# A change to a kernel

A Trainium2 kernel in Tile. Each change is traced through the code before it is run; then its result is given, and at the end why.

## The inputs

From the reference program:

~~~python
D_MODEL = 1024
BATCH = 1
SEQ = 1024
DEPTH = 1
EXPAND = 2
D_MIX = EXPAND * D_MODEL
HEAD_DIM = 64
D_SSD = D_MIX // 2
D_SB = D_MIX - D_SSD
N_SSD_HEADS = D_SSD // HEAD_DIM
N_SB_HEADS = D_SB // HEAD_DIM
SSD_GROUPS = 2
SSD_STATE = 128
CONV_WIDTH = 4
D_CONV = D_SSD + 2 * SSD_GROUPS * SSD_STATE
SSD_CHUNK = 128
SB_BLOCK = 128
D_FF = -(-8 * D_MODEL // (3 * 256)) * 256
N_MOD = 6
EPS = 1e-6
IN_SPLITS = [int(s) for s in np.cumsum([D_SSD, D_CONV, N_SSD_HEADS, D_SB, D_SB])]
D_IN_PROJ = IN_SPLITS[-1] + D_SB
kernel_name = "hymba_ssd_stickbreaking_adaln_block"
_drawn_inputs = setup_inputs
def setup_inputs(seed: int = 0) -> dict:
    key = jax.random.key(seed)
    ks = jax.random.split(key, 24)
    f32 = jnp.float32
    nrm = lambda k, shape, s: jax.random.normal(k, shape, f32) * s
    dt0 = jnp.exp(jax.random.uniform(ks[8], (DEPTH, N_SSD_HEADS), f32,
                                     float(np.log(1e-3)), float(np.log(1e-1))))
    dt_bias = dt0 + jnp.log(-jnp.expm1(-dt0))
    return {
        "x": nrm(ks[0], (BATCH, SEQ, D_MODEL), 1.0),
        "c": nrm(ks[1], (BATCH, D_MODEL), 1.0),
        "w_ada": nrm(ks[2], (DEPTH, D_MODEL, N_MOD * D_MODEL), 0.5 * D_MODEL ** -0.5),
        "b_ada": nrm(ks[3], (DEPTH, N_MOD * D_MODEL), 0.01),
        "norm1_w": 1.0 + nrm(ks[4], (DEPTH, D_MODEL), 0.02),
        "w_in": nrm(ks[5], (DEPTH, D_MODEL, D_IN_PROJ), D_MODEL ** -0.5),
        "conv_w": nrm(ks[6], (DEPTH, CONV_WIDTH, D_CONV), CONV_WIDTH ** -0.5),
        "conv_b": nrm(ks[7], (DEPTH, D_CONV), 0.01),
        "dt_bias": dt_bias,
        "a_log": jnp.log(jax.random.uniform(ks[9], (DEPTH, N_SSD_HEADS), f32, 1.0, 16.0)),
        "d_skip": 1.0 + nrm(ks[10], (DEPTH, N_SSD_HEADS), 0.02),
        "ssd_norm_w": 1.0 + nrm(ks[11], (DEPTH, D_SSD), 0.02),
        "q_norm_w": 1.0 + nrm(ks[12], (DEPTH, HEAD_DIM), 0.02),
        "k_norm_w": 1.0 + nrm(ks[13], (DEPTH, HEAD_DIM), 0.02),
        "w_out": nrm(ks[14], (DEPTH, D_MIX, D_MODEL), D_MIX ** -0.5),
        "norm2_w": 1.0 + nrm(ks[15], (DEPTH, D_MODEL), 0.02),
        "w_gate": nrm(ks[16], (DEPTH, D_MODEL, D_FF), D_MODEL ** -0.5),
        "w_up": nrm(ks[17], (DEPTH, D_MODEL, D_FF), D_MODEL ** -0.5),
        "w_down": nrm(ks[18], (DEPTH, D_FF, D_MODEL), D_FF ** -0.5),
    }
def setup_inputs(seed=0):
    import zlib
    import numpy as np
    out = dict(_drawn_inputs(seed))
    spreads = {}
    factors = {'b_ada': 4.602,
     'norm1_w': 8.0,
     'conv_b': 47.218,
     'd_skip': 64.0,
     'ssd_norm_w': 24.376,
     'q_norm_w': 8.0,
     'k_norm_w': 8.0,
     'norm2_w': 8.0}
    for name, (base, spread) in spreads.items():
        noise = np.random.default_rng([zlib.crc32(name.encode()), seed]).standard_normal(out[name].shape)
        drawn = base * np.exp(spread * noise) if base else spread * noise
        out[name] = __import__('jax').numpy.asarray(drawn.astype(out[name].dtype))
    for name, factor in factors.items():
        out[name] = (out[name] * factor).astype(out[name].dtype)
    return out
~~~

## The kernel

This version passes the check below. Parts that the changes do not touch are left out, as marked.

~~~python
from contextlib import ExitStack
import concourse.bass as bass
import concourse.tile as tile
from concourse import mybir
from concourse.masks import make_identity
F32 = mybir.dt.float32
F32R = mybir.dt.float32r
I32 = mybir.dt.int32
AF = mybir.ActivationFunctionType
ALU = mybir.AluOpType
PSUM = bass.MemoryType.PSUM
DRAM = bass.MemoryType.DRAM
P = 128
S = 1024
D = 1024
KT = D // P
TB = S // P
H = 16
HD = 64
# ... lines 20 to 24 left out
def build(tc, t, dbg=None, stop=None):
    nc = tc.nc
    dbg = dbg or {}
    dma = nc.sync.dma_start
    st = ExitStack()
    def mm(out, lhsT, rhs, start, stop):
        nc.tensor.matmul(out, lhsT, rhs, start=start, stop=stop)
    def mm3(out, sh, sl, mh, ml, start, stop):
        mm(out, sh, mh, start, False)
        mm(out, sh, ml, False, False)
        mm(out, sl, mh, False, stop)
    def f32(ap):
        return ap.bitcast(F32)
    def lo_of(lo, src, hi):
        nc.vector.tensor_tensor(out=lo, in0=src, in1=f32(hi), op=ALU.subtract)
    x_d = t["x"][0]
    w_ada = t["w_ada"][0]
    w_in = t["w_in"][0]
    w_out = t["w_out"][0]
    w_gate, w_up, w_down = t["w_gate"][0], t["w_up"][0], t["w_down"][0]
    def kview(w, c0, n):
        return w[:, c0:c0 + n].rearrange("(k p) c -> p k c", p=P)
    const = st.enter_context(tc.tile_pool(name="const", bufs=1))
# ... lines 48 to 56 stand in the diff
    nc.gpsimd.memset(ones, 1.0)
    tri = const.tile([P, P], F32, name="tri")
    nc.gpsimd.affine_select(out=tri, in_=ones, compare_op=ALU.is_ge, fill=0.0, base=0,
                            pattern=[[1, P]], channel_multiplier=-1)
    sfx = const.tile([P, P], F32, name="sfx")
    nc.gpsimd.affine_select(out=sfx, in_=ones, compare_op=ALU.is_ge, fill=0.0, base=-1,
                            pattern=[[-1, P]], channel_multiplier=1)
    cols0 = const.tile([P, 80], F32, name="cols0")
    cols1 = const.tile([P, 62], F32, name="cols1")
    badaT = cols0[:, 8:56]
    n1T, n2T, ssdnT = cols0[:, 56:64], cols0[:, 64:72], cols0[:, 72:80]
    convw, convb = cols1[:, 0:48], cols1[:, 48:60]
    qnw, knw = cols1[:, 60:61], cols1[:, 61:62]
    cond = const.tile([P, KT], F32, name="cond")
    modT = const.tile([P, 32], F32, name="modT")
    sc2 = const.tile([P, KT], F32, name="sc2")
    sh2 = modT[:, 8:16]
    tiny = st.enter_context(tc.tile_pool(name="tiny", bufs=2))
    def rsqrt(n, src, scale, tag):
        v = tiny.tile([P, n], F32, tag=tag + "v", name="rs_v")
        y = tiny.tile([P, n], F32, tag=tag + "y", name="rs_y")
        u = tiny.tile([P, n], F32, tag=tag + "u", name="rs_u")
        nc.vector.tensor_scalar(out=v, in0=src, scalar1=scale, scalar2=EPS, op0=ALU.mult, op1=ALU.add)
        nc.vector.tensor_scalar(out=y.bitcast(I32), in0=v.bitcast(I32), scalar1=-0.5,
                                scalar2=RSQRT_MAGIC, op0=ALU.mult, op1=ALU.add)
        for _ in range(3):
            nc.vector.tensor_tensor(out=u, in0=y, in1=y, op=ALU.mult)
            nc.vector.scalar_tensor_tensor(out=u, in0=u, scalar=-0.5, in1=v, op0=ALU.mult, op1=ALU.mult)
            nc.vector.scalar_tensor_tensor(out=y, in0=u, scalar=1.5, in1=y, op0=ALU.add, op1=ALU.mult)
        return y
    apool = st.enter_context(tc.tile_pool(name="apool", bufs=16))
    def page(name):
        return apool.tile([P, S], F32R, tag="page", name=name)
    hh = [page(f"hh{k}") for k in range(KT)]
    hl = [page(f"hl{k}") for k in range(KT)]
    xw = ExitStack()
    xwp = xw.enter_context(tc.tile_pool(name="xwp", bufs=3))
    psx = xw.enter_context(tc.tile_pool(name="psx", bufs=4, space=PSUM))
    xw_tiles = {}
    def load_x_weights(g, b):
        fb = [4 * g, 4 * g + 1, 4 * g + 2, 4 * g + 3, 8 + g, 10 + g][b]
        c0 = D + fb * P
        raw = xwp.tile([P, KT, P], F32, tag="xraw", bufs=2, name="xraw")
        hi = xwp.tile([P, KT, P], F32R, tag="xhi", name="xhi")
        lo = xwp.tile([P, KT, P], F32R, tag="xlo", name="xlo")
        dma(out=raw, in_=kview(w_in, c0, P))
        for k2 in range(0, KT, 4):
            s = slice(k2, k2 + 4)
            nc.scalar.copy(hi[:, s], raw[:, s])
            lo_of(lo[:, s], raw[:, s], hi[:, s])
        xw_tiles[g, b] = (hi, lo, fb)
    with tc.tile_pool(name="start", bufs=1) as sp, tc.tile_pool(name="ps0", bufs=1, space=PSUM) as ps0:
        rows0 = sp.tile([80, P], F32, name="rows0")
        dma(out=rows0[0:8, :], in_=t["c"][0].rearrange("(r p) -> r p", p=P))
        dma(out=rows0[8:56, :], in_=t["b_ada"][0].rearrange("(r p) -> r p", p=P))
        dma(out=rows0[56:64, :], in_=t["norm1_w"][0].rearrange("(r p) -> r p", p=P))
        dma(out=rows0[64:72, :], in_=t["norm2_w"][0].rearrange("(r p) -> r p", p=P))
        dma(out=rows0[72:80, :], in_=t["ssd_norm_w"][0].rearrange("(r p) -> r p", p=P))
# ... lines 115 to 127 left out
        dma(out=rows1[0:48, :], in_=t["conv_w"][0].rearrange("j (r p) -> (j r) p", p=P))
        dma(out=rows1[48:60, :], in_=t["conv_b"][0].rearrange("(r p) -> r p", p=P))
# ... lines 130 to 132 left out
        for rows, n, cols in ((rows0, 80, cols0), (rows1, 62, cols1)):
            pt = ps0.tile([P, 512], F32, tag="tr", bufs=2, name="pt")
            nc.tensor.transpose(out=pt[:, :n], in_=rows, identity=ident[:n, :n])
            nc.vector.tensor_copy(cols, pt[:, :n])
        nc.vector.tensor_scalar(out=qnw, in0=qnw, scalar1=HD ** -0.5, scalar2=None, op0=ALU.mult)
        nc.scalar.activation(cond, cols0[:, 0:8], AF.Sigmoid)
        nc.vector.tensor_tensor(out=cond, in0=cond, in1=cols0[:, 0:8], op=ALU.mult)
        ssq = sp.tile([P, TB], F32, name="ssq")
        for i in range(0, TB, 2):
            for ii in (i, i + 1):
                junk = sp.tile([P, D], F32, tag="junk", name="junk")
                nc.scalar.activation(junk, xt[ii], AF.Square, accum_out=ssq[:, ii:ii + 1])
            r = rsqrt(2, ssq[:, i:i + 2], 1.0 / D, "n1")
            for ii in (i, i + 1):
# ... lines 147 to 161 stand in the diff
            nc.vector.scalar_tensor_tensor(out=scc, in0=pc[:, 2:4], scalar=1.0,
                                           in1=badaT[:, 8 + 2 * j:10 + 2 * j], op0=ALU.add, op1=ALU.add)
            nc.vector.tensor_tensor(out=scc, in0=scc, in1=n1T[:, 2 * j:2 * j + 2], op=ALU.mult)
            for kk in range(2):
                k = 2 * j + kk
                for half in range(2):
                    pt = ps0.tile([P, 512], F32, tag="tr", bufs=2, name="pt")
                    for i in range(4):
                        nc.tensor.transpose(out=pt[:, i * P:(i + 1) * P],
                                            in_=xt[4 * half + i][:, k * P:(k + 1) * P], identity=ident)
# ... lines 172 to 178 stand in the diff
            dma(out=dbg["hT"][0, k], in_=f32(hh[k]))
            dma(out=dbg["hT"][1, k], in_=f32(hl[k]))
    if stop == "hT":
        xw.close(); st.close(); return
    def x_matmuls(g, bs):
        res = {}
        for b in bs:
            for half in range(2):
                res[b, half] = psx.tile([P, 512], F32, tag="px", name="px")
        def one(b, half, k):
            hi, lo, _ = xw_tiles[g, b]
            s = slice(half * 512, half * 512 + 512)
            mm3(res[b, half], hi[:, k], lo[:, k], hh[k][:, s], hl[k][:, s], k == 0, k == KT - 1)
# ... lines 192 to 201 left out
    def x_block(g, bs):
        res = x_matmuls(g, bs)
        for b in bs:
            fb = xw_tiles[g, b][2]
            u = xwp.tile([P, S + 3], F32, tag="xu", bufs=2, name="xu")
            nc.gpsimd.memset(u[:, 0:3], 0.0)
            for half in range(2):
                nc.scalar.copy(u[:, 3 + 512 * half:515 + 512 * half], res[b, half])
            v = xwp.tile([P, S], F32, tag="xv", bufs=2, name="xv")
            nc.gpsimd.tensor_scalar(out=v, in0=u[:, 0:S], scalar1=convw[:, fb:fb + 1],
                                    scalar2=convb[:, fb:fb + 1], op0=ALU.mult, op1=ALU.add)
            for j in range(1, 4):
                nc.vector.scalar_tensor_tensor(out=v, in0=u[:, j:j + S], scalar=convw[:, 12 * j + fb:12 * j + fb + 1],
                                               in1=v, op0=ALU.mult, op1=ALU.add)
            sg = xwp.tile([P, S], F32, tag="xsg", bufs=1, name="xsg")
            nc.scalar.activation(sg, v, AF.Sigmoid)
# ... lines 218 to 260 stand in the diff
    dtw = dtt.tile([P, KT, H], F32, name="dtw")
    dma(out=dtw, in_=kview(w_in, 2560, H))
    dtw2 = dtt.tile([P, KT, 2 * H], F32R, name="dtw2")
    nc.scalar.copy(dtw2[:, :, 0:H], dtw)
    lo_of(dtw2[:, :, H:], dtw, dtw2[:, :, 0:H])
    dtu = dtt.tile([2 * H, S], F32, name="dtu")
    for half in range(2):
        s = slice(half * 512, half * 512 + 512)
        pu = ps("pu")
        for k in range(KT):
            mm(pu[0:2 * H, :], dtw2[:, k], hh[k][:, s], k == 0, False)
            mm(pu[0:2 * H, :], dtw2[:, k], hl[k][:, s], False, k == KT - 1)
        nc.scalar.copy(dtu[:, s], pu[0:2 * H, :])
# ... lines 274 to 280 left out
        dma(out=bc16[:, i], in_=t[n].broadcast_to([P, H]))
# ... lines 282 to 285 left out
        nc.scalar.activation(a, x, AF.Sigmoid, scale=-1.0)
# ... lines 287 to 314 left out
    mm(pcs[:, 0:CH], tri, adt, True, True)
    mm(pcs[:, CH:2 * CH], sfx, adt, True, True)
    mm(pcs[:, 2 * CH:3 * CH], ones, adt, True, True)
    cs = dtp.tile([P, CH], F32, name="cs")
    nc.vector.tensor_copy(cs, pcs[:, 0:CH])
    ex3 = dtp.tile([P, 3 * CH], F32, name="ex3")
    pos_exp(ex3, pcs[:, 0:3 * CH], 3 * CH, "x")
    ecs, edec, etot = ex3[:, 0:CH], ex3[:, CH:2 * CH], ex3[:, 2 * CH:]
    ptc = ps("ptc")
    nc.tensor.transpose(out=ptc[:, 0:CH], in_=cs, identity=ident)
    csT = dtt.tile([P, CH], F32, name="csT")
    nc.scalar.copy(csT, ptc[:, 0:CH])
# ... lines 327 to 333 stand in the diff
        for k in range(KT):
            raw = zp.tile([P, 512], F32, tag="zraw", bufs=3, name="zraw")
            w = zp.tile([P, 2, 512], F32R, tag="zw", bufs=8, name="zw")
            dma(out=raw, in_=w_in[k * P:(k + 1) * P, g * 512:(g + 1) * 512])
            nc.scalar.copy(w[:, 0], raw)
            lo_of(w[:, 1], raw, w[:, 0])
            res.append(w)
        return res
    def h8(ap):
        return ap.rearrange("p (h d) -> p h d", d=HD)
    def hb(col):
        return col.unsqueeze(2).to_broadcast([P, 8, HD])
    def ssd_group(g):
        zw = load_z_weights(g)
        prev = None
        for c in range(TB):
            tok = slice(c * P, (c + 1) * P)
            hc = slice(c * H + g * 8, c * H + g * 8 + 8)
            xc = sq.tile([P, 6, P], F32, tag="xc", bufs=2, name="xc")
            dma(out=xc, in_=xbc_s[g, :, :, tok].rearrange("b p t -> p b t"))
            BT, CT = xc[:, 4], xc[:, 5]
            pt = ps("pt")
            nc.tensor.transpose(out=pt[:, 0:P], in_=BT, identity=ident)
            mm(pt[:, P:2 * P], BT, CT, True, True)
            btok = sq.tile([P, P], F32, tag="btok", name="btok")
            nc.scalar.copy(btok, pt[:, 0:P])
            scT = sq.tile([P, P], F32, tag="scT", name="scT")
            nc.vector.tensor_tensor(out=scT, in0=pt[:, P:2 * P], in1=tri, op=ALU.mult)
            px = ps("px_t")
            for i in range(4):
# ... lines 364 to 370 stand in the diff
            if prev is not None:
                pyo = ps("pyo")
                mm(pyo, CT, prev, True, True)
                yo = sq.tile([P, 512], F32, tag="yo", bufs=1, name="yo")
                nc.vector.tensor_tensor(out=h8(yo), in0=h8(pyo), in1=hb(ecs[:, hc]), op=ALU.mult)
                nc.vector.tensor_tensor(out=yy, in0=yy, in1=yo, op=ALU.add)
            if c + 1 < TB:
                pst = ps("pst")
                mm(pst, btok, xdd, True, True)
                new = sq.tile([P, 512], F32, tag="state", name="state")
                if prev is None:
                    nc.scalar.copy(new, pst)
                else:
                    nc.vector.tensor_tensor(out=h8(new), in0=h8(prev), in1=hb(etot[:, hc]), op=ALU.mult)
                    nc.vector.tensor_tensor(out=new, in0=new, in1=pst, op=ALU.add)
                prev = new
            pyd = ps("pyd")
            for q in range(2):
                seg = sq.tile([P, 4, P], F32, tag="seg", bufs=3, name="seg")
                r0 = (c * H + g * 8 + q * 4) * P
# ... lines 391 to 399 stand in the diff
                    mm(pyd[:, hs], seg[:, i], xdt[:, hs], True, True)
            nc.vector.tensor_tensor(out=yy, in0=yy, in1=pyd, op=ALU.add)
            pz = psx.tile([P, 512], F32, tag="px", name="pz")
            for k in range(KT):
                mm3(pz, hh[k][:, tok], hl[k][:, tok], zw[k][:, 0], zw[k][:, 1], k == 0, k == KT - 1)
            sz = sq.tile([P, 512], F32, tag="sz", bufs=2, name="sz")
# ... lines 406 to 421 stand in the diff
        x_block(1, (b,))
    ssd_group(1)
    if "yssd" in dbg:
        dma(out=dbg["yssd"], in_=yssd_s)
        dma(out=dbg["dt"], in_=dtv)
    ssd.close()
    xw.close()
# ... lines 429 to 467 stand in the diff
                pp = psp.tile([P, 512], F32, tag="pp", name="pp")
# ... lines 469 to 504 stand in the diff
        a = (n // 2 + P - 1) // P * P
        return [(a, n), (0, a)]
    def attention(p):
        for hd in range(2):
            kp = kp_t[p, hd]
            for i in range(4):
                ws = []
# ... lines 512 to 520 stand in the diff
                        mm(pl[:, 0:c1 - c0], qs_t[p, i][:, hd, 0, qc], kp[:, c0:c1], True, False)
# ... lines 522 to 527 stand in the diff
                    nc.vector.tensor_tensor(out=be[:, 0:n], in0=be[:, 0:n], in1=pr[:, 1:n + 1], op=ALU.mult)
                    ws.append(be)
                wts = []
                for jp in range(i + 1):
                    pt = pst_.tile([P, 512], F32, tag="pt", name="ptw")
                    for j2 in range(2):
                        js = slice((2 * jp + j2) * P, (2 * jp + j2 + 1) * P)
                        if jp < i or j2 == 0:
                            nc.tensor.transpose(out=pt[:, j2 * 256:j2 * 256 + P], in_=ws[0][:, js], identity=ident)
                            nc.tensor.transpose(out=pt[:, j2 * 256 + P:j2 * 256 + 256], in_=ws[1][:, js], identity=ident)
                        else:
                            nc.tensor.transpose(out=pt[:, 256:384], in_=ws[1][:, js], identity=ident)
                    m = 512 if jp < i else 384
                    wh = ap2.tile([P, 512], F32R, tag="wth", bufs=4, name="wth")
                    wl = ap2.tile([P, 512], F32R, tag="wtl", bufs=4, name="wtl")
                    nc.scalar.copy(wh[:, 0:m], pt[:, 0:m])
                    lo_of(wl[:, 0:m], pt[:, 0:m], wh[:, 0:m])
                    wts.append((wh, wl))
                pa = psa.tile([P, 512], F32, tag="pa", name="pa")
                for j in range(2 * i + 2):
                    sv = v_t[p, j // 2][:, j & 1, hd]
                    wh, wl = wts[j // 2]
                    if j < 2 * i + 1:
                        o, c = pa[:, 0:256], slice((j & 1) * 256, (j & 1) * 256 + 256)
                    else:
# ... lines 553 to 651 stand in the diff
    dma(out=g2b, in_=mod_rows[:, 3 * D:4 * D].broadcast_to([P, D]))
    a_t = {}
    def gate_up(f):
        hi = fp2.tile([P, KT, 2, P], F32R, tag="ghi", name="ghi")
        lo = fp2.tile([P, KT, 2, P], F32R, tag="glo", name="glo")
        for k4 in range(0, KT, 4):
            raw = fp2.tile([P, 4, 2, P], F32, tag="graw", bufs=2, name="graw")
            s = slice(k4, k4 + 4)
            dma(out=raw[:, :, 0], in_=kview(w_gate, f * P, P)[:, s])
            dma(out=raw[:, :, 1], in_=kview(w_up, f * P, P)[:, s])
            nc.scalar.copy(hi[:, s], raw)
            lo_of(lo[:, s], raw, hi[:, s])
        for half in range(2):
            s = slice(half * 512, half * 512 + 512)
            pg = psg.tile([P, 512], F32, tag="gu", name="pg")
# ... lines 667 to 679 left out
    def down(fs, last):
        for ct in range(2):
            cs_ = slice(ct * 512, ct * 512 + 512)
# ... lines 683 to 691 left out
            for i in range(TB):
                po = pso.tile([P, 512], F32, tag="po", name="pdn")
# ... lines 694 to 724 left out
~~~

## The check

Each version is built for the chip and then run in the instruction-level simulator with its race detector on. The run must end, and the outputs must be finite and agree with the reference within bounds. A version can fail by a data race, a semaphore race, a deadlock, NaN or inf, wrong values, a read of memory that it has not written, or a refusal by the build. The simulator fills memory that was never written with NaN and refuses most reads of bytes that still belong to an earlier tile. Tile gives a tile its slot at its first write; tiles of one tag take their slots in the order in which the code first writes them, while other ready work may be reordered; a deadlock over slots is found when the kernel is built.

## Change 1, to the kernel above

~~~diff
--- before.py
+++ after.py
@@ -48,9 +48,9 @@
     dram = st.enter_context(tc.tile_pool(name="dram", bufs=1, space=DRAM))
     xbc_s = dram.tile([NG, 6, P, S], F32, name="xbc_s")
     csT_s = dram.tile([P, P], F32, name="csT_s")
-    yssd_s = dram.tile([D, S], F32, name="yssd_s")
+    yssd_s = dram.tile([TB, P, KT, P], F32, name="yssd_s")
     mod_s = dram.tile([32, P], F32, name="mod_s")
-    ysb_s = dram.tile([D, S], F32, name="ysb_s")
+    ysb_s = dram.tile([TB, 2, 2, HD, KT, P], F32, name="ysb_s")
     ident = const.tile([P, P], F32, name="ident")
     make_identity(nc, ident)
     ones = const.tile([P, P], F32, name="ones")
@@ -147,15 +147,20 @@
                 nc.vector.tensor_scalar(out=xt[ii], in0=xt[ii], scalar1=r[:, ii - i:ii - i + 1],
                                         scalar2=None, op0=ALU.mult)
         for j in range(4):
-            acc = sp.tile([P, 512], F32, tag="acc", bufs=2, name="acc")
             raw = ada_raw[j].rearrange("p k a b -> p k (a b)")
-            nc.vector.tensor_scalar(out=acc, in0=raw[:, 0], scalar1=cond[:, 0:1], scalar2=None, op0=ALU.mult)
-            for k in range(1, KT):
-                nc.vector.scalar_tensor_tensor(out=acc, in0=raw[:, k], scalar=cond[:, k:k + 1], in1=acc,
-                                               op0=ALU.mult, op1=ALU.add)
             pc = ps0.tile([P, 4], F32, tag="pc", bufs=2, name="pc")
-            for i in range(4):
-                mm(pc[:, i:i + 1], acc[:, i * P:(i + 1) * P], ones[:, 0:1], True, True)
+            if j < 2:
+                for i in range(4):
+                    for k in range(KT):
+                        mm(pc[:, i:i + 1], raw[:, k, i * P:(i + 1) * P], cond[:, k:k + 1], k == 0, k == KT - 1)
+            else:
+                acc = sp.tile([P, 512], F32, tag="acc", bufs=2, name="acc")
+                nc.vector.tensor_scalar(out=acc, in0=raw[:, 0], scalar1=cond[:, 0:1], scalar2=None, op0=ALU.mult)
+                for k in range(1, KT):
+                    nc.vector.scalar_tensor_tensor(out=acc, in0=raw[:, k], scalar=cond[:, k:k + 1], in1=acc,
+                                                   op0=ALU.mult, op1=ALU.add)
+                for i in range(4):
+                    mm(pc[:, i:i + 1], acc[:, i * P:(i + 1) * P], ones[:, 0:1], True, True)
             shc = sp.tile([P, 2], F32, tag="shc", bufs=4, name="shc")
             scc = sp.tile([P, 2], F32, tag="scc", bufs=4, name="scc")
             nc.vector.tensor_tensor(out=shc, in0=pc[:, 0:2], in1=badaT[:, 2 * j:2 * j + 2], op=ALU.add)
@@ -172,7 +177,7 @@
                     s = slice(half * 512, half * 512 + 512)
                     hf = sp.tile([P, 512], F32, tag="hf", bufs=3, name="hf")
                     nc.scalar.activation(hf, pt, AF.Identity, scale=scc[:, kk:kk + 1], bias=shc[:, kk:kk + 1])
-                    nc.vector.tensor_copy(hh[k][:, s], hf)
+                    nc.scalar.copy(hh[k][:, s], hf)
                     lo_of(hl[k][:, s], hf, hh[k][:, s])
     if "hT" in dbg:
         for k in range(KT):
@@ -218,43 +223,12 @@
             nc.vector.tensor_tensor(out=v, in0=v, in1=sg, op=ALU.mult)
             dma(out=xbc_s[g, b], in_=v)
     x_block(0, (4, 5))
-    for b in range(4):
-        load_x_weights(0, b)
-        x_block(0, (b,))
-    if "xbc" in dbg:
-        for b in (4, 5, 0, 1, 2, 3):
-            load_x_weights(1, b)
-            x_block(1, (b,))
-        dma(out=dbg["xbc"], in_=xbc_s)
-    if stop == "xbc":
-        xw.close(); st.close(); return
-    with tc.tile_pool(name="adap", bufs=1) as adp, tc.tile_pool(name="psad", bufs=1, space=PSUM) as psad:
-        for j in range(8):
-            c0 = 2 * D + 512 * j
-            acc = adp.tile([P, 512], F32, tag="acc", bufs=2, name="acc")
-            for k in range(KT):
-                raw = adp.tile([P, 512], F32, tag="raw", bufs=8, name="adaraw")
-                dma(out=raw, in_=w_ada[k * P:(k + 1) * P, c0:c0 + 512])
-                if k == 0:
-                    nc.vector.tensor_scalar(out=acc, in0=raw, scalar1=cond[:, 0:1], scalar2=None, op0=ALU.mult)
-                else:
-                    nc.vector.scalar_tensor_tensor(out=acc, in0=raw, scalar=cond[:, k:k + 1], in1=acc,
-                                                   op0=ALU.mult, op1=ALU.add)
-            pc = psad.tile([P, 4], F32, tag="pc", bufs=2, name="pc")
-            for i in range(4):
-                mm(pc[:, i:i + 1], acc[:, i * P:(i + 1) * P], ones[:, 0:1], True, True)
-            nc.vector.tensor_tensor(out=modT[:, 4 * j:4 * j + 4], in0=pc, in1=badaT[:, 16 + 4 * j:20 + 4 * j], op=ALU.add)
-        nc.vector.scalar_tensor_tensor(out=sc2, in0=modT[:, 16:24], scalar=1.0, in1=n2T, op0=ALU.add, op1=ALU.mult)
-        pg = psad.tile([P, P], F32, tag="pg", name="pgt")
-        nc.tensor.transpose(out=pg[0:32, :], in_=modT, identity=ident)
-        gT = adp.tile([32, P], F32, name="gT")
-        nc.vector.tensor_copy(gT, pg[0:32, :])
-        dma(out=mod_s, in_=gT)
     ssd = ExitStack()
+    zp = ssd.enter_context(tc.tile_pool(name="zp", bufs=1))
     dtp = ssd.enter_context(tc.tile_pool(name="dtp", bufs=1))
     dtx = ExitStack()
     dtt = dtx.enter_context(tc.tile_pool(name="dtt", bufs=1))
-    pss = ssd.enter_context(tc.tile_pool(name="pss", bufs=4, space=PSUM))
+    pss = ssd.enter_context(tc.tile_pool(name="pss", bufs=4, space=PSUM, reuse_waits="tile"))
     CH = TB * H
     def ps(name):
         return pss.tile([P, 512], F32, tag="ps", name=name)
@@ -327,7 +301,38 @@
     dma(out=csT_s, in_=csT)
     csT_rows = csT_s.rearrange("(o r) l -> o (r l)", o=1)
     dtx.close()
-    zp = ssd.enter_context(tc.tile_pool(name="zp", bufs=1))
+    for b in range(4):
+        load_x_weights(0, b)
+        x_block(0, (b,))
+    if "xbc" in dbg:
+        for b in (4, 5, 0, 1, 2, 3):
+            load_x_weights(1, b)
+            x_block(1, (b,))
+        dma(out=dbg["xbc"], in_=xbc_s)
+    if stop == "xbc":
+        ssd.close(); xw.close(); st.close(); return
+    with tc.tile_pool(name="adap", bufs=1, reuse_waits="tile") as adp:
+        for j in range(8):
+            c0 = 2 * D + 512 * j
+            acc = adp.tile([P, 512], F32, tag="acc", bufs=2, name="acc")
+            for k in range(KT):
+                raw = adp.tile([P, 512], F32, tag="raw", bufs=8, name="adaraw")
+                dma(out=raw, in_=w_ada[k * P:(k + 1) * P, c0:c0 + 512])
+                if k == 0:
+                    nc.vector.tensor_scalar(out=acc, in0=raw, scalar1=cond[:, 0:1], scalar2=None, op0=ALU.mult)
+                else:
+                    nc.vector.scalar_tensor_tensor(out=acc, in0=raw, scalar=cond[:, k:k + 1], in1=acc,
+                                                   op0=ALU.mult, op1=ALU.add)
+            pc = ps("pc_")[:, 0:4]
+            for i in range(4):
+                mm(pc[:, i:i + 1], acc[:, i * P:(i + 1) * P], ones[:, 0:1], True, True)
+            nc.vector.tensor_tensor(out=modT[:, 4 * j:4 * j + 4], in0=pc, in1=badaT[:, 16 + 4 * j:20 + 4 * j], op=ALU.add)
+        nc.vector.scalar_tensor_tensor(out=sc2, in0=modT[:, 16:24], scalar=1.0, in1=n2T, op0=ALU.add, op1=ALU.mult)
+        pg = ps("pgt")[:, 0:P]
+        nc.tensor.transpose(out=pg[0:32, :], in_=modT, identity=ident)
+        gT = adp.tile([32, P], F32, name="gT")
+        nc.vector.tensor_copy(gT, pg[0:32, :])
+        dma(out=mod_s, in_=gT)
     sq = ssd.enter_context(tc.tile_pool(name="sq", bufs=2, reuse_waits="tile"))
     def load_z_weights(g):
         res = []
@@ -364,7 +369,7 @@
                 nc.tensor.transpose(out=px[:, i * P:(i + 1) * P], in_=xc[:, i], identity=ident)
             xdt = sq.tile([P, 512], F32, tag="xdt", name="xdt")
             nc.vector.tensor_tensor(out=h8(xdt), in0=h8(px), in1=hb(dtv[:, hc]), op=ALU.mult)
-            yy = sq.tile([P, 512], F32, tag="yy", name="yy")
+            yy = sq.tile([P, 512], F32, tag="yy", bufs=4, name="yy")
             nc.vector.tensor_tensor(out=h8(yy), in0=h8(px), in1=hb(dskip[:, g * 8:g * 8 + 8]), op=ALU.mult)
             xdd = sq.tile([P, 512], F32, tag="xdd", bufs=1, name="xdd")
             nc.vector.tensor_tensor(out=h8(xdd), in0=h8(xdt), in1=hb(edec[:, hc]), op=ALU.mult)
@@ -391,9 +396,8 @@
                 dma(out=seg.rearrange("p h l -> p (h l)"), in_=csT_rows[:, r0:r0 + 4 * P].broadcast_to([P, 4 * P]))
                 for i in range(4):
                     col = c * H + g * 8 + q * 4 + i
-                    nc.vector.tensor_scalar(out=seg[:, i], in0=seg[:, i], scalar1=cs[:, col:col + 1],
-                                            scalar2=0.0, op0=ALU.subtract, op1=ALU.min)
-                nc.scalar.activation(seg, seg, AF.Exp)
+                    nc.scalar.activation(seg[:, i], seg[:, i], AF.Relu, scale=-1.0, bias=cs[:, col:col + 1])
+                nc.scalar.activation(seg, seg, AF.Exp, scale=-1.0)
                 nc.vector.tensor_tensor(out=seg, in0=seg, in1=scT.unsqueeze(1).to_broadcast([P, 4, P]), op=ALU.mult)
                 for i in range(4):
                     hs = slice((q * 4 + i) * HD, (q * 4 + i + 1) * HD)
@@ -406,16 +410,23 @@
             nc.scalar.activation(sz, pz, AF.Sigmoid)
             nc.vector.tensor_tensor(out=sz, in0=sz, in1=pz, op=ALU.mult)
             nc.vector.tensor_tensor(out=yy, in0=yy, in1=sz, op=ALU.mult)
-            ssq = tiny.tile([P, 1], F32, tag="yssq", name="yssq")
-            nc.scalar.activation(sz, yy, AF.Square, accum_out=ssq)
-            r = rsqrt(1, ssq, 1.0 / 512, "yn")
-            nc.vector.tensor_scalar(out=yy, in0=yy, scalar1=r, scalar2=None, op0=ALU.mult)
-            pyt = ps("pyt")
-            for i in range(4):
-                nc.tensor.transpose(out=pyt[:, i * P:(i + 1) * P], in_=yy[:, i * P:(i + 1) * P], identity=ident)
-            yt = sq.tile([P, 4, P], F32, tag="yt", bufs=2, name="yt")
-            nc.scalar.copy(yt.rearrange("p a b -> p (a b)"), pyt)
-            dma(out=yssd_s.rearrange("(b p) t -> p b t", p=P)[:, 4 * g:4 * g + 4, tok], in_=yt)
+            if c % 2 == 0:
+                ssq = tiny.tile([P, 2], F32, tag="yssq", name="yssq")
+                ys = []
+            nc.scalar.activation(sz, yy, AF.Square, accum_out=ssq[:, c % 2:c % 2 + 1])
+            ys.append(yy)
+            if c % 2 == 0:
+                continue
+            r = rsqrt(2, ssq, 1.0 / 512, "yn")
+            for cc in range(2):
+                y = ys[cc]
+                nc.scalar.activation(y, y, AF.Copy, scale=r[:, cc:cc + 1])
+                pyt = ps("pyt")
+                for i in range(4):
+                    nc.tensor.transpose(out=pyt[:, i * P:(i + 1) * P], in_=y[:, i * P:(i + 1) * P], identity=ident)
+                yt = sq.tile([P, 4, P], F32, tag="yt", bufs=2, name="yt")
+                nc.scalar.copy(yt.rearrange("p a b -> p (a b)"), pyt)
+                dma(out=yssd_s[c - 1 + cc, :, 4 * g:4 * g + 4], in_=yt)
     ssd_group(0)
     for b in (4, 5, 0, 1, 2, 3):
         load_x_weights(1, b)
@@ -429,39 +440,41 @@
     if stop == "yssd":
         st.close(); return
     at = ExitStack()
-    ap1 = at.enter_context(tc.tile_pool(name="ap1", bufs=1, reuse_waits="tile"))
-    ap2 = at.enter_context(tc.tile_pool(name="ap2", bufs=2, reuse_waits="tile"))
-    psp = at.enter_context(tc.tile_pool(name="psp", bufs=2, space=PSUM, reuse_waits="tile"))
-    psl = at.enter_context(tc.tile_pool(name="psl", bufs=2, space=PSUM, reuse_waits="tile"))
-    pst_ = at.enter_context(tc.tile_pool(name="pst", bufs=2, space=PSUM, reuse_waits="tile"))
-    psq = at.enter_context(tc.tile_pool(name="psq", bufs=1, space=PSUM, reuse_waits="tile"))
-    psa = at.enter_context(tc.tile_pool(name="psa", bufs=1, space=PSUM, reuse_waits="tile"))
+    def apool_(name, bufs=1, **kw):
+        return at.enter_context(tc.tile_pool(name=name, bufs=bufs, reuse_waits="tile", **kw))
+    apw, apq, ap1, ap2 = apool_("apw"), apool_("apq"), apool_("ap1"), apool_("ap2")
+    psp = apool_("psp", 2, space=PSUM)
+    psq = apool_("psq", 1, space=PSUM)
+    psl = apool_("psl", 2, space=PSUM)
+    pst_ = apool_("pst", 2, space=PSUM)
+    psa = apool_("psa", 1, space=PSUM)
     NP = H // 2
     NQS = 5
+    qs_tiles = [apq.tile([P, 2, 2, 256], F32R, name=f"qs{i}") for i in range(NQS)]
+    for q in qs_tiles:
+        nc.gpsimd.memset(f32(q)[64:128, 0, 1], 0.0)
+        nc.gpsimd.memset(f32(q)[0:64, 1, 1], 0.0)
     idz = ap1.tile([P, S], F32, name="idz")
     nc.gpsimd.memset(idz[:, 0:S - P], 0.0)
     nc.gpsimd.tensor_copy(idz[:, S - P:], ident)
-    qs_tiles = [ap1.tile([P, 2, 2, 256], F32R, name=f"qs{i}") for i in range(NQS)]
-    for q in qs_tiles:
-        nc.gpsimd.memset(f32(q)[64:128, 0, 1], 0.0)
-        nc.gpsimd.memset(f32(q)[0:64, 1, 1], 0.0)
     w_pages, kp_t, qs_t, v_t = {}, {}, {}, {}
     def qkv_weights(p):
         for k in range(KT):
-            raw = ap2.tile([P, 3, P], F32, tag="wraw", bufs=3, name="wraw")
-            w = ap2.tile([P, 2, 3 * P], F32R, tag="wp", bufs=10, name="wp")
+            raw = apw.tile([P, 3, P], F32, tag="wraw", bufs=3, name="wraw")
+            w = apw.tile([P, 2, 3 * P], F32R, tag="wp", bufs=10, name="wp")
             src = w_in[k * P:(k + 1) * P, 2576:5648].rearrange("p (a c) -> p a c", c=D)[:, :, p * P:(p + 1) * P]
             dma(out=raw, in_=src)
             rf = raw.rearrange("p a c -> p (a c)")
-            nc.scalar.copy(w[:, 0], rf)
+            nc.gpsimd.tensor_scalar(out=w[:, 0], in0=rf, scalar1=1.0, scalar2=0.0, op0=ALU.mult, op1=ALU.add)
             lo_of(w[:, 1], rf, w[:, 0])
             w_pages[p, k] = w
-    def qkv(p):
+    def qkv(p, early):
+        hp = (lambda: tc.high_priority(offset=early)) if early else ExitStack
         for hd in range(2):
-            kp_t[p, hd] = ap2.tile([P, S], F32R, tag="kp", bufs=4, name="kp")
+            kp_t[p, hd] = apq.tile([P, S], F32R, tag="kp", bufs=4, name="kp")
         for u in range(4):
-            raw = ap2.tile([P, 2, 256], F32, tag="qkraw", name="qkraw")
-            vt = ap2.tile([P, 2, 2, P], F32R, tag="vt", bufs=5, name="vt")
+            raw = apq.tile([P, 2, 384], F32, tag="qkraw", bufs=3, name="qkraw")
+            vt = apq.tile([P, 2, 2, P], F32R, tag="vt", bufs=5, name="vt")
             v_t[p, u] = vt
             for t2 in range(2):
                 tok = slice((2 * u + t2) * P, (2 * u + t2 + 1) * P)
@@ -469,36 +482,45 @@
                 for k in range(KT):
                     w = w_pages[p, k]
                     mm3(pp[:, 0:384], hh[k][:, tok], hl[k][:, tok], w[:, 0], w[:, 1], k == 0, k == KT - 1)
-                nc.scalar.copy(raw[:, t2], pp[:, 0:256])
-                pv = pp[:, 256:384].rearrange("p (h d) -> p h d", d=HD)
-                nc.scalar.copy(vt[:, t2, :, 0:HD], pv)
-                nc.vector.tensor_tensor(out=vt[:, t2, :, HD:], in0=pv, in1=f32(vt)[:, t2, :, 0:HD], op=ALU.subtract)
-            r8 = raw.rearrange("p t (a d) -> p (t a) d", d=HD)
-            sqv = ap2.tile([P, 8, HD], F32, tag="sqv", bufs=1, name="sqv")
-            nc.scalar.activation(sqv, r8, AF.Square)
-            red = tiny.tile([P, 8], F32, tag="qkred", name="qkred")
-            nc.vector.tensor_reduce(out=red, in_=sqv, op=ALU.add, axis=mybir.AxisListType.X)
-            r = rsqrt(8, red, 1.0 / HD, "qk")
-            nc.vector.tensor_tensor(out=r8, in0=r8, in1=r.unsqueeze(2).to_broadcast([P, 8, HD]), op=ALU.mult)
+                with hp():
+                    nc.scalar.copy(raw[:, t2], pp[:, 0:384])
+            with hp():
+                rv = raw[:, :, 256:384].rearrange("p t (h d) -> p t h d", d=HD)
+                for t2 in range(2):
+                    nc.gpsimd.tensor_scalar(out=vt[:, t2, :, 0:HD], in0=rv[:, t2], scalar1=1.0, scalar2=0.0,
+                                            op0=ALU.mult, op1=ALU.add)
+                    nc.vector.tensor_tensor(out=vt[:, t2, :, HD:], in0=rv[:, t2], in1=f32(vt)[:, t2, :, 0:HD],
+                                            op=ALU.subtract)
+                r4 = raw[:, :, 0:256].rearrange("p t (a d) -> p t a d", d=HD)
+                sqv = apq.tile([P, 2, 4, HD], F32, tag="sqv", bufs=1, name="sqv")
+                nc.scalar.activation(sqv.rearrange("p t a d -> p t (a d)"), raw[:, :, 0:256], AF.Square)
+                red = tiny.tile([P, 8], F32, tag="qkred", name="qkred")
+                nc.vector.tensor_reduce(out=red, in_=sqv.rearrange("p t a d -> p (t a) d"), op=ALU.add,
+                                        axis=mybir.AxisListType.X)
+                r = rsqrt(8, red, 1.0 / HD, "qk").rearrange("p (t a) -> p t a", a=4)
+                for t2 in range(2):
+                    nc.vector.tensor_tensor(out=r4[:, t2], in0=r4[:, t2],
+                                            in1=r[:, t2].unsqueeze(2).to_broadcast([P, 4, HD]), op=ALU.mult)
             pq = psq.tile([P, 512], F32, tag="pq", name="pq")
-            for i in range(2):
-                for t2 in range(2):
-                    nc.tensor.transpose(out=pq[:, (2 * i + t2) * P:(2 * i + t2 + 1) * P],
-                                        in_=raw[:, t2, i * P:(i + 1) * P], identity=ident)
             qs = qs_tiles[(4 * p + u) % NQS]
             qs_t[p, u] = qs
             tok = slice(u * 256, u * 256 + 256)
-            for hd in range(2):
-                own = slice(hd * HD, hd * HD + HD)
-                oth = slice(HD - hd * HD, 2 * HD - hd * HD)
-                kp = kp_t[p, hd]
-                nc.scalar.activation(qs[own, hd, 0], pq[own, 0:256], AF.Copy, scale=qnw[own])
-                nc.scalar.activation(kp[own, tok], pq[own, 256:512], AF.Copy, scale=knw[own])
-                nc.scalar.activation(qs[oth, hd, 0], pq[own, 0:256], AF.Copy, scale=qnw[own])
-                nc.vector.scalar_tensor_tensor(out=qs[own, hd, 1], in0=pq[own, 0:256], scalar=qnw[own],
-                                               in1=f32(qs)[own, hd, 0], op0=ALU.mult, op1=ALU.subtract)
-                nc.vector.scalar_tensor_tensor(out=kp[oth, tok], in0=pq[own, 256:512], scalar=knw[own],
-                                               in1=f32(kp)[own, tok], op0=ALU.mult, op1=ALU.subtract)
+            with hp():
+                for i in range(2):
+                    for t2 in range(2):
+                        nc.tensor.transpose(out=pq[:, (2 * i + t2) * P:(2 * i + t2 + 1) * P],
+                                            in_=raw[:, t2, i * P:(i + 1) * P], identity=ident)
+                for hd in range(2):
+                    own = slice(hd * HD, hd * HD + HD)
+                    oth = slice(HD - hd * HD, 2 * HD - hd * HD)
+                    kp = kp_t[p, hd]
+                    nc.scalar.activation(qs[own, hd, 0], pq[own, 0:256], AF.Copy, scale=qnw[own])
+                    nc.scalar.activation(kp[own, tok], pq[own, 256:512], AF.Copy, scale=knw[own])
+                    nc.scalar.activation(qs[oth, hd, 0], pq[own, 0:256], AF.Copy, scale=qnw[own])
+                    nc.vector.scalar_tensor_tensor(out=qs[own, hd, 1], in0=pq[own, 0:256], scalar=qnw[own],
+                                                   in1=f32(qs)[own, hd, 0], op0=ALU.mult, op1=ALU.subtract)
+                    nc.vector.scalar_tensor_tensor(out=kp[oth, tok], in0=pq[own, 256:512], scalar=knw[own],
+                                                   in1=f32(kp)[own, tok], op0=ALU.mult, op1=ALU.subtract)
     def chunks(n):
         if n <= 512:
             return [(0, n)]
@@ -512,9 +534,9 @@
                 for qb in (2 * i, 2 * i + 1):
                     n = (qb + 1) * P
                     big = "b" if n > 512 else "s"
-                    be = ap2.tile([P, 1024 if big == "b" else 512], F32, tag="be" + big, name="be")
-                    pr = ap2.tile([P, 1028 if big == "b" else 516], F32, tag="pr" + big, name="pr")
-                    nc.gpsimd.memset(pr[:, n:n + 1], 0.0)
+                    m = 1024 if big == "b" else 512
+                    bp = ap2.tile([P, 2 * m + 4], F32, tag="bp" + big, name="bp")
+                    be, pr = bp[:, 0:m], bp[:, m:]
                     qc = slice((qb & 1) * P, (qb & 1) * P + P)
                     for c0, c1 in chunks(n):
                         pl = psl.tile([P, 512], F32, tag="pl", name="pl")
@@ -522,6 +544,8 @@
                         mm(pl[:, 0:c1 - c0], qs_t[p, i][:, hd, 1, qc], kp[:, c0:c1], False, True)
                         nc.scalar.activation(pr[:, c0:c1], pl[:, 0:c1 - c0], AF.Sigmoid, scale=-1.0)
                         nc.scalar.activation(be[:, c0:c1], pl[:, 0:c1 - c0], AF.Sigmoid)
+                    nc.gpsimd.tensor_scalar(out=pr[:, n:n + 1], in0=pr[:, n - 1:n], scalar1=0.0, scalar2=0.0,
+                                            op0=ALU.mult, op1=ALU.add)
                     rev = pr[:, 0:n][:, ::-1]
                     nc.vector.tensor_tensor_scan(out=rev, data0=rev, data1=idz[:, S - n:][:, ::-1], initial=0.0,
                                                  op0=ALU.mult, op1=ALU.max)
@@ -553,99 +577,101 @@
                         o, c = pa[:, P:256], slice(256, 384)
                     mm(o, sv, wh[:, c], j == 0, False)
                     mm(o, sv, wl[:, c], False, j == 2 * i + 1)
-                yt = ap2.tile([HD, 256], F32, tag="yth", name="yth")
-                y2 = ap2.tile([HD, 256], F32, tag="yt2", name="yt2")
-                nc.scalar.copy(yt, pa[HD:P, 0:256])
-                nc.vector.tensor_tensor(out=y2, in0=pa[0:HD, 0:256], in1=yt, op=ALU.add)
-                dma(out=ysb_s[(2 * p + hd) * HD:(2 * p + hd + 1) * HD, i * 256:(i + 1) * 256], in_=y2)
+                yt = ap2.tile([P, 2, P], F32, tag="yth", bufs=3, name="yth")
+                nc.scalar.copy(yt.rearrange("p a b -> p (a b)"), pa[:, 0:256])
+                dma(out=ysb_s[2 * i:2 * i + 2, hd].rearrange("t v d k c -> (v d) t k c")[:, :, p], in_=yt)
     qkv_weights(0)
-    qkv(0)
+    qkv(0, 0)
     for p in range(NP):
         if p + 1 < NP:
             qkv_weights(p + 1)
+        p0 = tc.cur_priority
         attention(p)
         if p + 1 < NP:
-            qkv(p + 1)
+            qkv(p + 1, tc.cur_priority - p0)
     if "ysb" in dbg:
         dma(out=dbg["ysb"], in_=ysb_s)
     at.close()
     if stop == "ysb":
         st.close(); return
-    x1p = st.enter_context(tc.tile_pool(name="x1p", bufs=1, reuse_waits="tile"))
     psg = st.enter_context(tc.tile_pool(name="psg", bufs=4, space=PSUM, reuse_waits="tile"))
     pso = st.enter_context(tc.tile_pool(name="pso", bufs=2, space=PSUM, reuse_waits="tile"))
     psr = st.enter_context(tc.tile_pool(name="psr", bufs=2, space=PSUM, reuse_waits="tile"))
+    x1p = st.enter_context(tc.tile_pool(name="x1p", bufs=1, side="right", reuse_waits="tile"))
     ou = ExitStack()
     opp = ou.enter_context(tc.tile_pool(name="opp", bufs=2, reuse_waits="tile"))
     mod_rows = mod_s.rearrange("(o r) p -> o (r p)", o=1)
     x1 = [x1p.tile([P, D], F32, name=f"x1_{i}") for i in range(TB)]
+    g1b = opp.tile([P, D], F32, bufs=1, name="g1b")
+    def out_weights(part, tiles):
+        res = {}
+        for ct in range(2):
+            for k in range(KT):
+                raw = opp.tile([P, 512], F32, tag="oraw", bufs=2, name="oraw")
+                w = tiles(f"ow{part}{ct}{k}")
+                dma(out=raw, in_=w_out[part * D + k * P:part * D + (k + 1) * P, ct * 512:ct * 512 + 512])
+                if part == 0:
+                    nc.scalar.activation(w[:, 0:512], raw, AF.Copy, scale=ssdnT[:, k:k + 1])
+                    nc.vector.scalar_tensor_tensor(out=w[:, 512:], in0=raw, scalar=ssdnT[:, k:k + 1],
+                                                   in1=f32(w)[:, 0:512], op0=ALU.mult, op1=ALU.subtract)
+                else:
+                    nc.scalar.copy(w[:, 0:512], raw)
+                    lo_of(w[:, 512:], raw, w[:, 0:512])
+                res[ct, k] = w
+        return res
+    def out_part(part, i, w):
+        raw = opp.tile([P, KT, P], F32, tag="yraw", bufs=1, name="yraw")
+        hi = opp.tile([P, KT, P], F32R, tag="yhi", name="yhi")
+        lo = opp.tile([P, KT, P], F32R, tag="ylo", name="ylo")
+        if part == 0:
+            dma(out=raw, in_=yssd_s[i])
+            nc.scalar.copy(hi, raw)
+            lo_of(lo, raw, hi)
+        else:
+            for hd in range(2):
+                dma(out=raw[hd * HD:hd * HD + HD], in_=ysb_s[i, hd, 0])
+            rb = opp.tile([P, KT, P], F32, tag="hn", bufs=1, name="rb")
+            for hd in range(2):
+                dma(out=rb[hd * HD:hd * HD + HD], in_=ysb_s[i, hd, 1])
+            nc.vector.tensor_tensor(out=raw, in0=raw, in1=rb, op=ALU.add)
+            nc.scalar.copy(hi, raw)
+            lo_of(lo, raw, hi)
+        for ct in range(2):
+            cs_ = slice(ct * 512, ct * 512 + 512)
+            po = pso.tile([P, 512], F32, tag="po", name="po")
+            for k in range(KT):
+                mm3(po, hi[:, k], lo[:, k], w[ct, k][:, 0:512], w[ct, k][:, 512:], k == 0, k == KT - 1)
+            tmp = opp.tile([P, 512], F32, tag="otmp", bufs=1, name="otmp")
+            nc.vector.tensor_tensor(out=tmp, in0=po, in1=g1b[:, cs_], op=ALU.mult)
+            nc.vector.tensor_tensor(out=x1[i][:, cs_], in0=x1[i][:, cs_], in1=tmp, op=ALU.add)
+    wa = out_weights(0, page)
+    dma(out=g1b, in_=mod_rows[:, 0:D].broadcast_to([P, D]))
     for i in range(TB):
         dma(out=x1[i], in_=x_d[i * P:(i + 1) * P, :])
-    g1b = opp.tile([P, D], F32, bufs=1, name="g1b")
-    dma(out=g1b, in_=mod_rows[:, 0:D].broadcast_to([P, D]))
-    def load_y(src, pages):
-        hi, lo = pages
-        for k in range(KT):
-            for half in range(2):
-                s = slice(half * 512, half * 512 + 512)
-                raw = opp.tile([P, 512], F32, tag="oraw", bufs=3, name="yraw")
-                dma(out=raw, in_=src[k * P:(k + 1) * P, s])
-                nc.scalar.copy(hi[k][:, s], raw)
-                lo_of(lo[k][:, s], raw, hi[k][:, s])
-    def out_part(part, hi, lo):
-        for ct in range(2):
-            cs_ = slice(ct * 512, ct * 512 + 512)
-            wp = []
-            for k in range(KT):
-                raw = opp.tile([P, 512], F32, tag="oraw", bufs=3, name="oraw")
-                w = opp.tile([P, 2, 512], F32R, tag="ow", bufs=8, name="ow")
-                dma(out=raw, in_=w_out[part * D + k * P:part * D + (k + 1) * P, cs_])
-                if part == 0:
-                    nc.scalar.activation(w[:, 0], raw, AF.Copy, scale=ssdnT[:, k:k + 1])
-                    nc.vector.scalar_tensor_tensor(out=w[:, 1], in0=raw, scalar=ssdnT[:, k:k + 1], in1=f32(w)[:, 0],
-                                                   op0=ALU.mult, op1=ALU.subtract)
-                else:
-                    nc.scalar.copy(w[:, 0], raw)
-                    lo_of(w[:, 1], raw, w[:, 0])
-                wp.append(w)
-            for i in range(TB):
-                po = pso.tile([P, 512], F32, tag="po", name="po")
-                tok = slice(i * P, (i + 1) * P)
-                for k in range(KT):
-                    mm3(po, hi[k][:, tok], lo[k][:, tok], wp[k][:, 0], wp[k][:, 1], k == 0, k == KT - 1)
-                tmp = opp.tile([P, 512], F32, tag="otmp", bufs=1, name="otmp")
-                nc.vector.tensor_tensor(out=tmp, in0=po, in1=g1b[:, cs_], op=ALU.mult)
-                nc.vector.tensor_tensor(out=x1[i][:, cs_], in0=x1[i][:, cs_], in1=tmp, op=ALU.add)
-    ya = ([page(f"yah{k}") for k in range(KT)], [page(f"yal{k}") for k in range(KT)])
-    load_y(yssd_s, ya)
-    out_part(0, *ya)
-    yb = tuple([opp.tile([P, S], F32R, bufs=1, name=f"yb{v}{k}") for k in range(KT)] for v in "hl")
-    load_y(ysb_s, yb)
-    out_part(1, *yb)
-    ou.close()
-    ff = ExitStack()
-    fp = ff.enter_context(tc.tile_pool(name="fp", bufs=2, reuse_waits="tile"))
+    for i in range(TB):
+        out_part(0, i, wa)
+    wb = out_weights(1, lambda n: opp.tile([P, S], F32R, bufs=1, name=n))
     h2h = [page(f"h2h{k}") for k in range(KT)]
     h2l = [page(f"h2l{k}") for k in range(KT)]
-    for half in range(2):
-        hn = []
-        for i in range(4 * half, 4 * half + 4):
-            h = fp.tile([P, D], F32, tag="hn", bufs=4, name="hn")
-            ssq = tiny.tile([P, 1], F32, tag="n2ssq", name="n2ssq")
-            nc.scalar.activation(h, x1[i], AF.Square, accum_out=ssq)
-            r = rsqrt(1, ssq, 1.0 / D, "n2")
-            nc.vector.tensor_scalar(out=h, in0=x1[i], scalar1=r, scalar2=None, op0=ALU.mult)
-            hn.append(h)
-        s = slice(half * 512, half * 512 + 512)
-        for k in range(KT):
+    for i in range(TB):
+        out_part(1, i, wb)
+        tok = slice(i * P, (i + 1) * P)
+        h = opp.tile([P, D], F32, tag="hn", bufs=1, name="hn")
+        ssq = tiny.tile([P, 1], F32, tag="n2ssq", name="n2ssq")
+        nc.scalar.activation(h, x1[i], AF.Square, accum_out=ssq)
+        r = rsqrt(1, ssq, 1.0 / D, "n2")
+        nc.vector.tensor_scalar(out=h, in0=x1[i], scalar1=r, scalar2=None, op0=ALU.mult)
+        for k4 in range(0, KT, 4):
             pt = psr.tile([P, 512], F32, tag="pr", name="pt2")
-            for i in range(4):
-                nc.tensor.transpose(out=pt[:, i * P:(i + 1) * P], in_=hn[i][:, k * P:(k + 1) * P], identity=ident)
-            hf = fp.tile([P, 512], F32, tag="hf2", bufs=2, name="hf2")
-            nc.scalar.activation(hf, pt, AF.Identity, scale=sc2[:, k:k + 1], bias=sh2[:, k:k + 1])
-            nc.vector.tensor_copy(h2h[k][:, s], hf)
-            lo_of(h2l[k][:, s], hf, h2h[k][:, s])
-    ff.close()
+            for k in range(k4, k4 + 4):
+                nc.tensor.transpose(out=pt[:, (k - k4) * P:(k - k4 + 1) * P], in_=h[:, k * P:(k + 1) * P], identity=ident)
+            for k in range(k4, k4 + 4):
+                hf = opp.tile([P, P], F32, tag="hf2", bufs=3, name="hf2")
+                nc.scalar.activation(hf, pt[:, (k - k4) * P:(k - k4 + 1) * P], AF.Identity, scale=sc2[:, k:k + 1],
+                                     bias=sh2[:, k:k + 1])
+                nc.vector.tensor_copy(h2h[k][:, tok], hf)
+                lo_of(h2l[k][:, tok], hf, h2h[k][:, tok])
+    ou.close()
     ff2 = ExitStack()
     fp2 = ff2.enter_context(tc.tile_pool(name="fp2", bufs=2, reuse_waits="tile"))
     g2b = fp2.tile([P, D], F32, bufs=1, name="g2b")
~~~

### Trace

1. The diff in order:
   - `yssd_s` and `ysb_s` get new DRAM shapes.
   - For `j < 2` the ada product runs on PE into `pc`.
   - `hh` is written by ScalarE.
   - The x blocks and ada rows move after the dt code; `psad` gives way to `ps`; `zp` opens earlier.
   - `yy` goes to 4 buffers; the decay uses Relu and Exp; the y norm runs on pairs of chunks.
   - Attention pools come from `apool_`. `qkraw` widens, GpSimd makes copies, `hp()` raises priority, `be` and `pr` merge into `bp`, and `yth` carries both halves.
   - The output projection keeps weights resident and merges norm 2; `x1p` moves to the right side.

2. Ada on PE. `raw[:, k, i*P:(i+1)*P]` is [128,128] and `cond[:, k:k+1]` is [128,1]. Column i runs k=0..7, start at 0 and stop at 7, before column i+1 starts. The Trainium skill (PSUM) says a first matmul clears only written-bits over its bank, not data. Column 0 is complete when column 1 clears, so its sum stays.

3. Banks. At the start `psx` 4 + `tr` 2 + `pc` 2 = 8. Later `psx` 4 + `pss` 4 = 8, since `psad` is gone. `pc_` and `pgt` take one `ps` slot each and are read by VectorE directly. In attention 2+1+2+2+1 = 8. No bank is missing.

4. Does the moved code read anything unwritten? The dt code needs `hh`, `hl`, `tri`, `sfx` and `ones`, all written before it. `mod_s` is written from `gT` before `mod_rows` is read, and `xbc_s` is written for group 0 before `ssd_group(0)`. Every producer still comes first.

5. Decay. Relu(-seg + cs) is max(cs-seg, 0), and Exp with scale -1 gives exp(min(seg-cs, 0)). This equals the old value and cannot exceed 1.

6. Pairs. At c=0, `ssq` column 0 is written and the loop continues. At c=1 column 1 is written, `rsqrt(2, ...)` reads both, and chunks 0 and 1 go to `yssd_s[0]` and `yssd_s[1]`. At c=7 the indices are 6 and 7. Two `yy` tiles stay live across a pair out of 4 slots. `yt` [128,4,128] matches `yssd_s[c, :, 4g:4g+4]`. Reading `yssd_s[i]` gives feature partition, k and token, as the matmul wants.

7. SSD space: `page` 65536, `xwp` printed tags about 53312, `zp` 38912, `sq` 43008, const 2816, tiny under 1 KiB, printed `dtp` tiles a few KiB. Some `dtp` lines are left out, so an exact total cannot be formed; the printed part is below the limit of about 208 KiB.

8. QKV views. `raw` [128,2,384] gives `rv` columns 256:384 and `r4` [128,2,4,64]. `r` as [128,2,4] broadcasts to [128,4,64] per t2. GpSimd reads `rf`, `rv` and `pr`, all SBUF, so the PSUM prohibition is respected. `ExitStack` called with no argument serves as an empty context when `early` is 0.

9. `ysb_s`. `(v d)` merges strides; index p of k selects the head pair. `yt` [128,2,128] holds value-high rows 0:64 and value-low rows 64:128, and the reader adds v=0 to v=1. Partition `hd*64+d` with k=p is feature (2p+hd)*64+d, as before.

10. Which depth do attention tags get? The helper is `def apool_(name, bufs=1, **kw)`, and the line `apw, apq, ap1, ap2 = apool_("apw"), apool_("apq"), apool_("ap1"), apool_("ap2")` passes none. So `ap2`, formerly `bufs=2`, now has 1. Of its tags, `wth` and `wtl` state 4 and `yth` states 3. `bp = ap2.tile([P, 2 * m + 4], F32, tag="bp" + big, name="bp")` states nothing, so `bps` and `bpb` have one slot each. In `apw` and `apq` the repeated tags `wraw`, `wp`, `kp`, `qkraw` and `vt` all state a depth, and `sqv` wants 1.

11. How many `bp` tiles must live at once? For each i the loop over `qb` makes two, with n = (2i+1)·128 and (2i+2)·128. For i=0: 128 and 256, both "s". i=1: 384 and 512, both "s". i=2: 640 and 768, both "b". i=3: 896 and 1024, both "b". Each pair shares one tag and `ws` keeps both `be` views. Could the first be released before the second is written, since only transposes read it once it is in `ws`?

12. i=0: `jp=0` transposes `ws[0]` block 0, then `ws[1]` block 0, then `ws[1]` block 1. The only read of `ws[0]` comes before any read of `ws[1]`, so the first tile can free its slot. This trip closes even with one slot.

13. i=2, even granting free reordering of transposes: `jp` is 0, 1, 2. Each `ptw` tile needs a slot of tag `pt`, and `pst` has 2. `ws[0]` is read in all three tiles, blocks 0 to 4, the last at `jp=2`, `j2=0`. Releasing bp(qb=4) therefore needs a transpose into the third `ptw`. That tile needs the slot of the first or second. Those are released after `nc.scalar.copy(wh[:, 0:m], pt[:, 0:m])` and `lo_of` with m=512, which read columns 128:256 and 384:512. These columns come from `ws[1]`, that is bp(qb=5). The first write of bp(qb=5), the sigmoid into `pr` or `be`, needs the only `bpb` slot, still held by bp(qb=4). The cycle is bp4 → third `ptw` → first `ptw` → bp5 → bp4.

14. Can raised priority open it? `hp()` covers only QKV work of the next pair, none of which frees `bpb` or `pt`. The first attention call meets the cycle anyway. At i=1 the two `ptw` tiles fit in two slots, so it depends on whether `ws[0]` transposes may pass `ws[1]` transposes in a bank; the verdict does not need that trip.

15. Remaining places. Attention space with one `bp` slot per tag: 35328 + 58368 + 4096 + 31808 = 129600, plus 65536 + 2816 + about 960 = 198912, well below the limit of about 208 KiB. In the output phase `rb` and `h` share `hn` with one slot, but `rb` ends at the add before `h` begins. `wa` fills 16 pages, and `h2h`/`h2l` are first written after all `out_part(0, i)`. Both close.

16. Weighing: values, banks and layouts hold where printed. The one-slot `bp` tag needs two live tiles, and at i=2 no order of instructions releases the first, so the build should find a slot deadlock before any simulation. The forecast is a deadlock.

Verdict before the run: it deadlocks (chance of passing: 4 in 100).

### Result

The version deadlocked.

~~~text
DeadlockException: Deadlock detected!
Tile bp_3994 (needed by I-3998, InstActivation from kernel.py::545) is waiting for a slot of tag 'bps' of pool 'ap2' (bufs=1); all of that tag's slots are held by bp_3985.
Tile pl_4052 (needed by I-4053, InstMatmult from kernel.py::31) is waiting for a slot of tag 'pl' (without tag= or offset=, a tile's tag is its name) of pool 'psl' (bufs=2); all of that tag's slots are held by pl_3995, pl_4047.
Tile bp_4046 (needed by I-4050, InstActivation from kernel.py::545) is waiting for a slot of tag 'bpb' of pool 'ap2' (bufs=1); all of that tag's slots are held by bp_4032.
Tile ptw_4060 (needed by I-4061, InstMatmult from kernel.py::560) is waiting for a slot of tag 'pt' of pool 'pst' (bufs=2); all of that tag's slots are held by ptw_4003, ptw_4012.
Tile vt_4515 (needed by I-4568, InstTensorScalarPtr from kernel.py::490) is waiting for a slot of tag 'vt' (without tag= or offset=, a tile's tag is its name) of pool 'apq' (bufs=5); all of that tag's slots are held by vt_3540, vt_3633, vt_3726, vt_3819, vt_4422.
Tile pq_4685 (needed by I-4686, InstMatmult from kernel.py::511) is waiting for a slot of tag 'pq' (without tag= or offset=, a tile's tag is its name) of pool 'psq' (bufs=1); all of that tag's slots are held by pq_4592.
Tile qkraw_5303 (needed by I-5330, InstTensorCopy from kernel.py::486) is waiting for a slot of tag 'qkraw' (without tag= or offset=, a tile's tag is its name) of pool 'apq' (bufs=3); all of that tag's slots are held by qkraw_4514, qkraw_4607, qkraw_4700.
Tile wp_5686 (needed by I-5688, InstTensorScalarPtr from kernel.py::468) is waiting for a slot of tag 'wp' (without tag= or offset=, a tile's tag is its name) of pool 'apw' (bufs=10); all of that tag's slots are held by wp_4794, wp_4799, wp_4804, wp_4809, wp_4814, wp_4819, wp_4824, wp_4829, wp_5676, wp_5681.
[cut]
~~~

## Trying a fix

Steps 10 and 11 found it: `bp` has one slot where `ws` keeps two. The message shows bp_3994 behind bp_3985 in `bps`, likely at i=1, which step 13 left open, and bp_4046 behind bp_4032 in `bpb`. Stating depth 2 on `bp` supplies both.

~~~diff
--- before.py
+++ after.py
@@ -536,5 +536,5 @@
                     big = "b" if n > 512 else "s"
                     m = 1024 if big == "b" else 512
-                    bp = ap2.tile([P, 2 * m + 4], F32, tag="bp" + big, name="bp")
+                    bp = ap2.tile([P, 2 * m + 4], F32, tag="bp" + big, bufs=2, name="bp")
                     be, pr = bp[:, 0:m], bp[:, m:]
                     qc = slice((qb & 1) * P, (qb & 1) * P + P)
~~~

Each trip of `i` can now write both `bp` tiles before any transpose, so `ptw` tiles fill and drain in order. The second slots add 4128 + 8224 = 12352 bytes, which takes step 15's 198912 to 211264, under about 212,800 by about 1,500. That narrow margin and a fault hidden in the output phase are the risks. The other tags with one slot hold no pair, so a pass is likely. Chance of passing: 83 in 100.

The patched version passed the check.

The pass confirms that two slots per `bp` tag cure the deadlock, and that the second slots still fit; the patched version was not run on a chip. It was step 14, not step 13, that left i=1 open. The merge of `be` and `pr` stays, and no part of the change is given up. The price is the 12352 bytes that the forecast counted. The default depth of `apool_` stays at one, so a further tag of `ap2` that states no depth would get one slot.

## Why change 1 failed

A tile that needs a slot when all of its tag's slots are held waits until a holder of its tag is released, and a holder is released only after its last access. A tag therefore needs as many slots as tiles that must be live together. The rule comes from the code and the message. Before the change `ap2` was opened with `bufs=2`, and `be` and `pr`, which stated no depth either, took two slots from it.

On a chip. The build stops while the instructions are being ordered, so no program exists and nothing reaches a chip.

The trace in hindsight. The forecast was right. Steps 10 and 11 decided it, and step 13's cycle at i=2 holds on recount: `ws[0]` has 5 blocks, the last read in the third `ptw`, with two `pt` slots. Step 14 left i=1 open; the message shows a wait on `bps` as well, so the stall likely began there. Step 7 rested partly on left-out `dtp` lines and said so. Step 15's 198912 bytes recounts, and the patched version, with its second slots, passed.

To carry over. When pools are rebuilt through a helper with a default depth, compare each pool's old and new `bufs`, and for every tag without its own depth count the tiles that must be live together before the first can be released.
